# A change to a kernel

A Trainium2 kernel in Tile. Each change is traced through the code before it is run; then its result is given, and at the end why.

## The inputs

From the reference program:

~~~python
D_MODEL = 1024
BATCH = 1
SEQ = 512
DEPTH = 1
CHUNK = 64
D_BRANCH = D_MODEL // 2
D_CONV = D_BRANCH
CONV_WIDTH = 3
D_RWKV = D_BRANCH
RWKV_HEAD_DIM = 64
RWKV_HEADS = D_RWKV // RWKV_HEAD_DIM
DECAY_LORA = 64
AICL_LORA = 64
GATE_LORA = 128
MEM_LEN = 256
MEM_HEADS = 4
D_MEM = D_BRANCH
MEM_HEAD_DIM = D_MEM // MEM_HEADS
N_BRANCH = 3
D_IN_PROJ = 3 * D_CONV + 3 * D_RWKV + D_MEM
N_GROUPS = 8
EXPERTS_PER_GROUP = 8
N_EXPERTS = N_GROUPS * EXPERTS_PER_GROUP
TOP_K = 2
D_EXPERT = 512
ROUTE_BLOCK = 128
NORM_EPS = 1e-6
GN_EPS = 64e-5
kernel_name = "hybrid_conv_rwkv7_memxattn_hmoe_block"
~~~

The reference program's inputs, by name, type and shape:

~~~text
x: float32 [1, 512, 1024]
mem: float32 [1, 256, 1024]
g_mix: float32 [1, 1024]
g_mem: float32 [1, 1024]
w_in: float32 [1, 1024, 3584]
conv_w: float32 [1, 512, 3]
mu_rkv: float32 [1, 3, 512]
mu_wag: float32 [1, 3, 1024]
w_lora1: float32 [1, 1024, 64]
w_lora2: float32 [1, 64, 512]
w0: float32 [1, 512]
a_lora1: float32 [1, 1024, 64]
a_lora2: float32 [1, 64, 512]
a0: float32 [1, 512]
g_lora1: float32 [1, 1024, 128]
g_lora2: float32 [1, 128, 512]
k_k: float32 [1, 512]
k_a: float32 [1, 512]
r_k: float32 [1, 8, 64]
ln_x_w: float32 [1, 512]
ln_x_b: float32 [1, 512]
w_kv_mem: float32 [1, 1024, 1024]
w_branch: float32 [1, 3, 512, 1024]
w_gate: float32 [1, 1024, 3072]
b_gate: float32 [1, 3072]
w_o: float32 [1, 1024, 1024]
g_ffn: float32 [1, 1024]
w_router_group: float32 [1, 1024, 8]
b_router_group: float32 [1, 8]
w_router_expert: float32 [1, 1024, 64]
b_router_expert: float32 [1, 64]
w_exp_gate: float32 [1, 64, 1024, 512]
w_exp_up: float32 [1, 64, 1024, 512]
w_exp_down: float32 [1, 64, 512, 1024]
g_final: float32 [1024]
~~~

## The kernel

This version passes the check below. Parts that the changes do not touch are left out, as marked.

~~~python
# ... lines 1 to 5 stand in the diff
from concourse._compat import with_exitstack
F32 = mybir.dt.float32
F32R = mybir.dt.float32r
I32 = mybir.dt.int32
AF = mybir.ActivationFunctionType
OP = mybir.AluOpType
AX = mybir.AxisListType
BF = mybir.dt.bfloat16
PSUM = bass.MemoryType.PSUM
T, D, MEM = 512, 1024, 256
NT, ND = T // 128, D // 128
HD, C, NC = 64, 64, 8
DEC = 0.6065306597126334
EPS, GN_EPS = 1e-6, 64e-5
def _spans(widths):
    out, o = {}, 0
    for n, w in widths:
        out[n] = (o, o + w)
        o += w
    return out, o
_COLS = [("g_mix", 8), ("g_mem", 8), ("mu_wag", 24), ("conv_w", 12), ("mu_rkv", 12), ("w0", 4),
         ("a0", 4), ("k_k", 4), ("k_a", 4), ("r_k", 4), ("b_gate", 24), ("g_ffn", 8)]
# ... lines 28 to 34 stand in the diff
EV, OD = slice(0, 64), slice(64, 128)
@with_exitstack
def block_kernel(ctx, tc, I, out, dbg=None):
    nc = tc.nc
    const = ctx.enter_context(tc.tile_pool(name="const", bufs=1))
    pv = const.tile([128, NPV], F32, name="pv")
    nc.scalar.dma_start(pv, I["pv"])
    ident = const.tile([128, 128], F32, name="ident")
    nc.scalar.dma_start(ident, I["ident"])
    one = const.tile([128, 1], F32, name="one")
    nc.vector.memset(one, 1.0)
    def par(name, i=0, n=None):
        a, b = PV[name]
        return pv[:, a + i:(b if n is None else a + i + n)]
# ... lines 49 to 51 left out
    psum = ctx.enter_context(tc.tile_pool(name="psum", bufs=1, space=PSUM))
    pro = ctx.enter_context(ExitStack())
    keep = pro.enter_context(tc.tile_pool(name="keep", bufs=1))
    wpool = {"f": pro.enter_context(tc.tile_pool(name="wf", bufs=2))}
    def split(hi, lo, src):
        nc.scalar.activation(hi, src, AF.Copy)
        nc.vector.tensor_tensor(lo, src, f(hi), op=OP.subtract)
    def split_w(src, shape, tag="f"):
        wh = wpool[tag].tile([128] + shape, F32R, name="wh")
        wl = wpool[tag].tile([128] + shape, F32R, name="wl")
        nc.scalar.activation(wh, src, AF.Copy)
        cnt[0] += 1
        eng = nc.gpsimd if cnt[0] % 3 else nc.vector
        eng.tensor_tensor(wl, src, f(wh), op=OP.subtract)
        return wh, wl
    def mm3(ps, wh, wl, xh, xl, nk, first=True, last=True, skip=False):
        for k in range(nk):
# ... lines 69 to 83 stand in the diff
    keep2 = pro.enter_context(ExitStack())
    yk = keep2.enter_context(tc.tile_pool(name="yk", bufs=1))
    yr = [yk.tile([128, T], F32, name=f"yr{k}") for k in range(4)]
    hpool = pro.enter_context(ExitStack())
    wpool["r"] = hpool.enter_context(tc.tile_pool(name="wr", bufs=2))
    big = hpool.enter_context(tc.tile_pool(name="big", bufs=1))
    hh = big.tile([128, ND, T], F32R, name="hh")
    hl = big.tile([128, ND, T], F32R, name="hl")
    H1 = lambda k: hh[:, k]
    H2 = lambda k: hl[:, k]
    def norm_t(pool, src, n, g, th, tl):
        xs = pool.tile([128, n, D], F32, name="xs")
        ss = pool.tile([128, n], F32, name="ss")
        for t in range(n):
            nc.sync.dma_start(xs[:, t], src[t * 128:(t + 1) * 128])
        for t in range(n):
            junk = pool.tile([128, D], F32, name="junk")
            s = ss[:, t:t + 1]
            nc.scalar.activation(junk, xs[:, t], AF.Square, accum_out=s)
            nc.vector.tensor_scalar(s, s, 1.0 / D, EPS, op0=OP.mult, op1=OP.add)
            nc.vector.reciprocal(s, s)
            nc.scalar.activation(s, s, AF.Sqrt)
            nc.vector.tensor_scalar(xs[:, t], xs[:, t], s, None, op0=OP.mult)
        for k in range(ND):
            ps = psum.tile([128, n, 128], F32, name="pr", bufs=2)
            for t in range(n):
                nc.tensor.transpose(ps[:, t], xs[:, t, k * 128:(k + 1) * 128], ident)
            pf = ps.rearrange("p a b -> p (a b)")
            nc.scalar.activation(th[:, k], pf, AF.Copy, scale=par(g, k, 1))
            nc.vector.scalar_tensor_tensor(tl[:, k], pf, par(g, k, 1), f(th[:, k]), op0=OP.mult, op1=OP.subtract)
    with tc.tile_pool(name="xin", bufs=1) as xin:
        norm_t(xin, I["x"], NT, "g_mix", hh, hl)
    rw = hpool.enter_context(tc.tile_pool(name="rw", bufs=1))
    cst = rw.tile([128, NCC], F32, name="cst")
    nc.scalar.dma_start(cst, I["cst"])
    bones, mask_e, mask_o, strict, id2 = (cst[:, CC[n][0]:CC[n][1]] for n, _ in _CC)
    fil = hpool.enter_context(tc.tile_pool(name="fil", bufs=1))
    ym = [yk.tile([128, T], F32, name=f"ym{k}") for k in range(4)]
    with tc.tile_pool(name="att", bufs=1) as at:
        km = at.tile([128, 2, 4, MEM], F32R, name="km")
        vm = at.tile([128, 2, 2, 512], F32R, name="vm")
        with tc.tile_pool(name="mem", bufs=1) as mp:
            mh = mp.tile([128, ND, MEM], F32R, name="mh")
            ml = mp.tile([128, ND, MEM], F32R, name="ml")
            norm_t(mp, I["mem"], 2, "g_mem", mh, ml)
            for h in range(4):
                ps = acc_r("pr", MEM)
                dense(ps, I["w_k"][h], lambda k: mh[:, k], lambda k: ml[:, k], tag="r")
# ... lines 132 to 138 stand in the diff
                    ms = slice(m * 128, (m + 1) * 128)
                    nc.tensor.matmul(pvs[m], mh[:, k, ms], wh, start=k == 0, stop=False)
                    nc.tensor.matmul(pvs[m], mh[:, k, ms], wl, start=False, stop=False)
                    nc.tensor.matmul(pvs[m], ml[:, k, ms], wh, start=False, stop=k == ND - 1)
            for m in range(2):
                split(vm[:, 0, m], vm[:, 1, m], pvs[m])
        sc = 128.0 ** -0.5
        ah = at
        for h in range(4):
            q = ah.tile([128, 2, T], F32R, name="q", bufs=2)
            ps = acc_r("pr")
            dense(ps, I["w_in"][24 + h], H1, H2, tag="r")
# ... lines 151 to 153 left out
            for t2 in range(2):
                ps = psum.tile([128, 2, MEM], F32, name="pt", bufs=2)
                for i in range(2):
                    ts = slice((2 * t2 + i) * 128, (2 * t2 + i + 1) * 128)
# ... lines 158 to 160 left out
                nc.vector.tensor_reduce(s[:, 0], ps, axis=AX.X, op=OP.max)
                nc.vector.tensor_scalar(s[:, 0], s[:, 0], -sc, None, op0=OP.mult)
                for i in range(2):
                    nc.scalar.activation(P[:, 2 * t2 + i], ps[:, i], AF.Exp, scale=sc, bias=s[:, 0, i:i + 1],
# ... lines 165 to 169 left out
            for m in range(2):
                ps = acc_r("pr")
                for t in range(NT):
                    nc.tensor.transpose(ps[:, t * 128:(t + 1) * 128], P[:, t, m * 128:(m + 1) * 128], ident)
                split(PT[:, 0, m], PT[:, 1, m], ps)
            ps = acc_r("pr")
            hs = slice(h * 128, (h + 1) * 128)
            mm3(ps, lambda k: vm[:, 0, k, hs], lambda k: vm[:, 1, k, hs], lambda k: PT[:, 0, k], lambda k: PT[:, 1, k], 2)
            nc.scalar.activation(ym[h], ps, AF.Copy)
    tw = rw.tile([128, T], F32, name="tw")
    sgt = rw.tile([128, T], F32, name="sgt")
    w2 = rw.tile([128, 2, 512], F32, name="w2")
    nc.sync.dma_start(w2[0:64, 0], I["w_lora2"])
    nc.sync.dma_start(w2[64:128, 0], I["a_lora2"])
    nc.sync.dma_start(w2[:, 1], I["g_lora2"])
    with tc.tile_pool(name="lora", bufs=1) as lo:
        w1 = lo.tile([128, 8, 256], F32, name="w1")
        for nm, c0, n in (("w_lora1", 0, 64), ("a_lora1", 64, 64), ("g_lora1", 128, 128)):
            nc.sync.dma_start(w1[:, :, c0:c0 + n], I[nm].rearrange("(k p) c -> p k c", p=128))
        wq = lo.tile([128, 8, 256], F32, name="wq")
        mu = par("mu_wag").rearrange("p (i k) -> p i k", i=3)
        for i, (c0, n) in enumerate(((0, 64), (64, 64), (128, 128))):
            nc.vector.tensor_tensor(wq[:, :, c0:c0 + n], w1[:, :, c0:c0 + n],
                                    mu[:, i].unsqueeze(2).to_broadcast([128, 8, n]), op=OP.mult)
        nc.vector.tensor_tensor(w1, w1, wq, op=OP.subtract)
        for i in range(2):
            cs = slice(i * 128, (i + 1) * 128)
            ps = acc_r()
            dense_t(ps, wq[:, :, cs], H1, H2, tag="r")
            qs = lo.tile([128, 1 + T], F32, name="qs", bufs=2)
            nc.vector.memset(qs[:, 0:1], 0.0)
            nc.scalar.activation(qs[:, 1:], ps, AF.Copy)
            ps = acc_r()
            dense_t(ps, w1[:, :, cs], H1, H2, tag="r")
            if i == 0:
                nc.vector.tensor_tensor(tw, ps, qs[:, 0:T], op=OP.add)
                nc.scalar.activation(tw[0:64], tw[0:64], AF.Tanh)
            else:
                nc.vector.tensor_tensor(sgt, ps, qs[:, 0:T], op=OP.add)
                nc.scalar.activation(sgt, sgt, AF.Sigmoid)
    omu = rw.tile([128, 12], F32, name="omu")
    nc.vector.tensor_scalar(omu, par("mu_rkv"), -1.0, 1.0, op0=OP.mult, op1=OP.add)
    lnw = rw.tile([128, 4, HD], F32, name="lnw")
    lnb = rw.tile([128, 4, HD], F32, name="lnb")
    for nm, t in (("ln_x_w", lnw), ("ln_x_b", lnb)):
        v = I[nm].rearrange("o (q e j c) -> o q e j c", q=2, e=2, j=2)
        for e, rows in ((1, EV), (0, OD)):
            nc.scalar.dma_start(t[rows].rearrange("p (q j) c -> p q j c", q=2),
                                v[:, :, e].to_broadcast([64, 2, 2, HD]))
    def rwkv_pass(rp, ps_):
# ... lines 220 to 222 left out
        V = rp.tile([128, 2, 64 + T + 64], F32, name="V")
# ... lines 224 to 226 left out
        for j in range(2):
            p = 2 * ps_ + j
            def two(nm):
                t = rp.tile([128, 2, T], F32, name=nm, tag="b4", bufs=4)
                return t[:, 0], t[:, 1]
            r, kx = two("rk")
            for i, dst in ((1, kx), (0, r), (2, V[:, j, 64:64 + T])):
                ps = acc_r()
                dense(ps, I["w_in"][12 + 4 * i + p], H1, H2, tag="r")
                sh = rp.tile([128, 1 + T], F32, name="sh")
                nc.vector.memset(sh[:, 0:1], 0.0)
                nc.scalar.activation(sh[:, 1:], ps, AF.Copy, scale=par("mu_rkv", 4 * i + p, 1))
                nc.vector.scalar_tensor_tensor(dst, ps, omu[:, 4 * i + p:4 * i + p + 1], sh[:, 0:T],
                                               op0=OP.mult, op1=OP.add)
            sg, ai = two("sa")
# ... lines 242 to 251 left out
            for c in range(NC):
                cs = slice(c * C, c * C + C)
# ... lines 254 to 271 left out
            pb = psum.tile([128, NC], F32, name="pr", bufs=2)
# ... lines 273 to 288 left out
            for e, rows in ((0, EV), (1, OD)):
# ... lines 290 to 292 left out
                for c2 in range(NC // 2):
                    pt = psum.tile([128, 2, 256], F32, name="pt", bufs=2)
# ... lines 295 to 305 left out
        NB = 2 * NC
# ... lines 307 to 309 left out
        for b in range(4):
            rows = slice(32 * b, 32 * b + 32)
            o = (b % 2) * 32
            src = Uf[rows, :, o:o + 32].rearrange("s c t -> s t c")
# ... lines 314 to 329 left out
        for b in range(4):
            rows = slice(32 * b, 32 * b + 32)
# ... lines 332 to 338 left out
            pw = psum.tile([128, NB, 32], F32, name="pr", bufs=2)
# ... lines 340 to 342 left out
            pw = psum.tile([128, NB, 32], F32, name="pr", bufs=2)
# ... lines 344 to 350 left out
            pw = psum.tile([128, 2, 128], F32, name="pr", bufs=2)
# ... lines 352 to 363 left out
        for c in range(NC):
# ... lines 365 to 369 left out
            for e, rows, krows in HE:
                kr = slice(0, 128) if c else krows
                for j in range(2):
                    nc.tensor.matmul(pch[rows, 0, j], AR[kr, j, c, 3 * e], R[kr, j, e, 0], start=True, stop=True)
            nc.vector.tensor_copy(RH, pch[:, 0])
            for e, rows, _ in HE:
                for j in range(2):
                    nc.tensor.matmul(pch[rows, 1, j], Xt[rows, j * NC + c], RH[rows, j], start=True, stop=True)
            nc.vector.tensor_copy(R[EV, :, 0, 1], pch[EV, 1])
            nc.scalar.activation(R[OD, :, 1, 1], pch[OD, 1], AF.Copy)
            if c + 1 < NC:
                window(c + 1)
            for e, rows, _ in HE:
                for j in range(2):
                    o = pco[:, j] if e else pch[:, 2, j]
                    nc.tensor.matmul(o, E2[:, j, e, c], R[:, j, e, 1], start=True, stop=c == 0)
                    if c:
                        nc.tensor.matmul(o, AR[rows, j, c, 1:3].rearrange("p s t -> p (s t)"), R[rows, j, e, 0],
                                         start=False, stop=True)
            if c < NC - 1:
                nc.vector.tensor_copy(RV[c + 1][EV, :, 0, 0], pch[EV, 2])
                nc.scalar.activation(RV[c + 1][OD, :, 1, 0], pco[OD], AF.Copy)
            nc.vector.tensor_copy(Y[OD, c], pch[OD, 2])
            nc.scalar.activation(Y[EV, c], pco[EV], AF.Copy)
        st = rp.tile([128, 2, NC, 2], F32, name="st")
        Yq = rp.tile([128, NC, 2, HD], F32, name="Yq", tag="b4", bufs=4)
        bc = lambda a: a.unsqueeze(3).to_broadcast([128, NC, 2, HD])
        nc.vector.tensor_reduce(st[:, 0], Y, axis=AX.X, op=OP.add)
        nc.vector.tensor_scalar(st[:, 1], st[:, 0], 1.0 / HD, None, op0=OP.mult)
        nc.vector.tensor_tensor(Y, Y, bc(st[:, 1]), op=OP.subtract)
        nc.scalar.activation(Yq, Y, AF.Square)
        nc.vector.tensor_reduce(st[:, 0], Yq, axis=AX.X, op=OP.add)
        nc.vector.tensor_scalar(st[:, 1], st[:, 0], 1.0 / HD, GN_EPS, op0=OP.mult, op1=OP.add)
        nc.vector.reciprocal(st[:, 1], st[:, 1])
        nc.scalar.activation(st[:, 1], st[:, 1], AF.Sqrt)
        lw = lnw[:, 2 * ps_:2 * ps_ + 2].unsqueeze(1).to_broadcast([128, NC, 2, HD])
        lb = lnb[:, 2 * ps_:2 * ps_ + 2].unsqueeze(1).to_broadcast([128, NC, 2, HD])
        nc.gpsimd.tensor_tensor(bv, bv, lb, op=OP.add)
        nc.vector.tensor_tensor(Y, Y, bc(st[:, 1]), op=OP.mult)
        nc.vector.tensor_tensor(Y, Y, lw, op=OP.mult)
        nc.vector.tensor_tensor(Y, Y, bv, op=OP.add)
# ... lines 411 to 413 left out
        for i in range(2):
            m = 2 * ps_ + i
            ps = acc_r()
            ms = slice(i * 128, i * 128 + 128)
            mm3(ps, lambda k: g2h[:, ms], lambda k: g2l[:, ms], lambda k: sgh[:, 0], lambda k: sgh[:, 1], 1)
            nc.scalar.activation(yr[m], ps, AF.Copy)
        for half in range(2):
            ps = psum.tile([128, 4, 2, C], F32, name="pr", bufs=2)
            for c in range(4):
                nc.tensor.transpose(ps[:, c].rearrange("p e t -> p (e t)"),
                                    Y[:, half * 4 + c].rearrange("p j i -> p (j i)"), ident)
# ... lines 425 to 427 left out
    with tc.tile_pool(name="rp", bufs=1) as rp:
        rwkv_pass(rp, 0)
        rwkv_pass(rp, 1)
    def gate(n, m, dst):
        ps = acc_r("pf")
        dense(ps, I["w_gate"][8 * n + m], H1, H2)
        nc.scalar.activation(dst, ps, AF.Sigmoid, bias=par("b_gate", 8 * n + m, 1))
    def proj(n, m, yh, yl, g, first, eng=nc.gpsimd):
        ps = acc_r("pf")
        dense(ps, I["w_branch"][8 * n + m], lambda k: yh[k], lambda k: yl[k], 4)
        if first:
            nc.vector.tensor_tensor(z[m], ps, g, op=OP.mult)
        else:
            nc.vector.tensor_tensor(g, ps, g, op=OP.mult)
            eng.tensor_tensor(z[m], z[m], g, op=OP.add)
    def kept(nm, o, n=4, dt=F32R):
        return [keep.tile([128, T], dt, name=f"{nm}{k}", tag=f"y{o + k}") for k in range(n)]
    ych, ycl = kept("ych", 0), kept("ycl", 4)
    for ct in range(4):
        ps = acc_r("pf")
        dense(ps, I["w_in"][4 + ct], H1, H2)
        cu = fil.tile([128, T + 2], F32, name="cu")
        nc.vector.memset(cu[:, 0:2], 0.0)
        nc.scalar.activation(cu[:, 2:], ps, AF.Copy)
        ps = acc_r("pf")
        dense(ps, I["w_in"][8 + ct], H1, H2)
        nc.vector.tensor_tensor(cu[:, 2:], ps, cu[:, 2:], op=OP.mult)
        cv = fil.tile([128, T], F32, name="cv")
        nc.vector.tensor_scalar(cv, cu[:, 0:T], par("conv_w", ct, 1), None, op0=OP.mult)
        for i in (1, 2):
            nc.vector.scalar_tensor_tensor(cv, cu[:, i:i + T], par("conv_w", 4 * i + ct, 1), cv,
                                           op0=OP.mult, op1=OP.add)
        ps = acc_r("pf")
        dense(ps, I["w_in"][ct], H1, H2)
        nc.vector.tensor_tensor(cv, ps, cv, op=OP.mult)
        split(ych[ct], ycl[ct], cv)
    for m in range(ND):
        g = fil.tile([128, T], F32, name="g", bufs=2)
        gate(0, m, g)
        proj(0, m, ych, ycl, g, True)
    ymh, yml = kept("ymh", 0), kept("yml", 4)
    for k in range(4):
        split(ymh[k], yml[k], ym[k])
    for m in range(ND):
        g = fil.tile([128, T], F32, name="g", bufs=2)
        gate(2, m, g)
        proj(2, m, ymh, yml, g, False)
    G1 = kept("G1", 0, ND, F32)
    for m in range(ND):
# ... lines 477 to 502 stand in the diff
    def slot(shape):
        i = nload[0] % sum(RING)
        nload[0] += 1
        return ring[0 if i < RING[0] else 1 if i < RING[0] + RING[1] else 2].tile(shape, F32, name=f"w{i}")
    def wload(src, parts=1):
        w = slot([128, 4096])
        n = 4096 // parts
        ready.append(w)
        for i in range(parts):
            nc.sync.dma_start(w[:, i * n:i * n + n], src[:, i * n:i * n + n])
            yield
    def w_in_p(w, e):
        return w[e].rearrange("(p k) c -> p (k c)", p=128)
    def group_loads(g, parts=1):
        for n in ("w_exp_gate", "w_exp_up", "w_exp_down"):
            ld = [wload(w_in_p(I[n], 2 * g + a), parts) for a in range(2)]
            yield from zip(*ld) if g == NG - 1 else chain(*ld)
    def ahead(n):
# ... lines 521 to 533 stand in the diff
            yrl.append(yk.tile([128, T], F32R, name=f"yrl{k}", tag=f"yr{k - 1}"))
        yrh.append(yk.tile([128, T], F32R, name=f"yrh{k}", tag=f"ym{k}"))
        split(yrh[k], yrl[k], yr[k])
    for m in range(ND):
        proj(1, m, yrh, yrl, G1[m], False, nc.vector)
        if m:
            zl.append(keep.tile([128, T], F32R, name=f"zl{m}", tag=f"z{m - 1}"))
        zh += kept("zh", m, 1)
# ... lines 542 to 559 stand in the diff
        nc.scalar.activation(sq, ps, AF.Square)
        if m == 1:
            sr = tp.tile([128, 1], F32, name="sr", bufs=1)
            nc.scalar.activation(sr, sq[:, 0:1], AF.Sqrt)
        for t in range(NT):
            nc.tensor.matmul(lg[:, t, 0:72], x2t[:, t * 128:(t + 1) * 128], wr[:, m], start=m == 0 and t == 0,
                             stop=False, skip_group_check=True)
        if 0 < m < ND - 1:
            nc.gpsimd.tensor_tensor(sqs, sqs, sq, op=OP.add)
        if m >= ND - 2:
            s = sqs if m == ND - 2 else sq
            for t in range(NT):
                nc.tensor.matmul(lg[:, t, 72:73], s[:, t * 128:(t + 1) * 128], one, start=False,
                                 stop=m == ND - 1 and t == NT - 1, skip_group_check=True)
        pt = acc_r("pr")
# ... lines 575 to 595 stand in the diff
    nc.scalar.activation(rs, rs, AF.Sqrt)
    L = lp.tile([128, NT, 72], F32, name="L")
    for t in range(NT):
        V.scalar_tensor_tensor(L[:, t], lg[:, t, 0:72], rs[:, t:t + 1], rb, op0=OP.mult, op1=OP.add)
    def small(nm, *shape, dt=F32):
        return lp.tile([128] + list(shape), dt, name=nm)
    def last(a, n):
        return a.unsqueeze(len(a.shape)).to_broadcast(list(a.shape) + [n])
    dsc = desc.unsqueeze(1).to_broadcast([128, NT, 8])
    def argmax(nm, x):
        m = small(nm + "x", NT)
        V.tensor_reduce(m, x, axis=AX.X, op=OP.max)
        h = small(nm + "h", NT, 8)
        V.tensor_tensor(h, x, last(m, 8), op=OP.is_equal)
        V.tensor_tensor(h, h, dsc, op=OP.mult)
        i = small(nm + "i", NT)
        V.tensor_reduce(i, h, axis=AX.X, op=OP.max)
        V.tensor_tensor(h, h, last(i, 8), op=OP.is_equal)
# ... lines 614 to 616 left out
    pick = mo.tile([128, NT, 8, 8], F32, name="pick", tag="ht", bufs=2)
    V.tensor_tensor(pick, L[:, :, 8:72].rearrange("p t (g e) -> p t g e", e=8), last(og, 8), op=OP.mult)
    el = small("el", NT, 8)
    V.tensor_reduce(el, pick.rearrange("p t g e -> p t e g"), axis=AX.X, op=OP.add)
    m1, o1 = argmax("e1", el)
    el2 = small("el2", NT, 8)
    V.scalar_tensor_tensor(el2, o1, -3.0e38, el, op0=OP.mult, op1=OP.add)
    m2, o2 = argmax("e2", el2)
    O = small("O", 2, NT, 64, dt=BF)
    for i, o in enumerate((o1, o2)):
        V.tensor_tensor(O[:, i].rearrange("p t (g e) -> p t g e", e=8), last(og, 8),
                        o.unsqueeze(2).to_broadcast([128, NT, 8, 8]), op=OP.mult)
    A = small("A", NT, 64, dt=BF)
    V.tensor_tensor(A, O[:, 0], O[:, 1], op=OP.add)
    trib = small("trib", 128, dt=BF)
    nc.gpsimd.tensor_copy(trib, tri)
    oneb = small("oneb", 128, dt=BF)
    nc.gpsimd.memset(oneb, 1.0)
    pos = psum.tile([128, NT + 1, 64], F32, name="pos", tag="pco")
    for t in (NT, 0, 1, 2, 3):
        for u in range(min(t + 1, NT)):
            nc.tensor.matmul(pos[:, t], trib if u == t else oneb, A[:, u], start=u == 0, stop=u == min(t, NT - 1))
    comb = small("comb", 2, NT)
    eg = small("eg", NT, 8)
    V.tensor_tensor(eg, lg8, last(mg, 8), op=OP.subtract)
    nc.scalar.activation(eg, eg, AF.Exp)
    p2 = small("p2", NT)
    V.tensor_tensor(p2, m2, m1, op=OP.subtract)
    nc.scalar.activation(p2, p2, AF.Exp)
    sg_ = small("sgs", NT)
    V.tensor_reduce(sg_, eg, axis=AX.X, op=OP.add)
# ... lines 648 to 653 stand in the diff
    nc.gpsimd.memset(m64, -float(CAP))
    ge = small("ge", 64)
    V.tensor_scalar(ci, pos[:, NT], float(127 - CAP), None, op0=OP.add)
    V.tensor_scalar(nb[:, 1:], ci, -128, None, op0=OP.bitwise_and)
    V.tensor_tensor_scan(ge, m64.to_broadcast([128, 64]), nb[:, 0:64], float(NG * 128), OP.add, OP.add)
    pe = small("pe", NT, 64)
    V.tensor_tensor(pe, pos[:, 0:NT], e64.unsqueeze(1).to_broadcast([128, NT, 64]), op=OP.add)
    sv = small("sv", NT, 64)
# ... lines 662 to 732 stand in the diff
        nc.scalar.activation(o, acc[:, t], AF.Square, accum_out=s)
        nc.vector.tensor_scalar(s, s, 1.0 / D, EPS, op0=OP.mult, op1=OP.add)
        nc.vector.reciprocal(s, s)
        nc.scalar.activation(s, s, AF.Sqrt)
        if t < 1:
            nc.scalar.activation(o, acc[:, t], AF.Copy, scale=s)
            nc.gpsimd.tensor_tensor(o, o, gfin, op=OP.mult)
        for n in range(2):
            cs = slice(n * 512, n * 512 + 512)
# ... lines 742 to 749 stand in the diff
                for a, r in enumerate(rows):
                    nc.tensor.matmul(ps[r], xgt[:, k, r], w[a][:, k * 512:(k + 1) * 512],
                                     start=k == 0, stop=k == 7, skip_group_check=True)
# ... lines 753 to 767 stand in the diff
                for n in range(2):
                    nc.tensor.matmul(py[n][r], ht[:, k, r], wd[a][:, k * 1024 + n * 512:k * 1024 + n * 512 + 512],
                                     start=k == 0, stop=k == 3, skip_group_check=True)
        ys = []
        for n in range(2):
            yh = mo.tile([128, 512], F32R, name="yh", bufs=2)
            yl = mo.tile([128, 512], F32R, name="yl", bufs=2)
            nc.scalar.activation(yh, py[n], AF.Copy, scale=wcol)
            nc.vector.scalar_tensor_tensor(yl, py[n], wcol, f(yh), op0=OP.mult, op1=OP.subtract)
            ys.append((yh, yl))
        for t in range(NT):
            for n, (yh, yl) in enumerate(ys):
                pm = acc_r("pf")
                nc.tensor.matmul(pm, oh[:, t * 128:(t + 1) * 128], yh, start=True, stop=False)
                nc.tensor.matmul(pm, oh[:, t * 128:(t + 1) * 128], yl, start=False, stop=True)
                a = acc[:, t, n * 512:(n + 1) * 512]
# ... lines 784 to 822 stand in the diff
            V.tensor_tensor_scan(bs, one.to_broadcast([128, 65]), nb, 0.0, OP.mult, OP.add)
            V.tensor_scalar(bs, bs, 1.0 / 128, None, op0=OP.mult)
            for h in range(0, NO, 8):
                be = mo.tile([128, 8, 64], F32, name="be", tag="yl", bufs=2)
                V.tensor_tensor(be, bs[:, 1:65].unsqueeze(1).to_broadcast([128, 8, 64]), last(b16[:, h:h + 8], 64), op=OP.is_le)
                V.tensor_reduce(nof[:, h:h + 8], be, axis=AX.X, op=OP.add)
            V.tensor_scalar(nof[:, 0:NO], nof[:, 0:NO], 63.0, None, op0=OP.min)
            V.tensor_copy(nof[:, NO:NO + 1], bs[:, 64:65])
            V.tensor_copy(nov, nof)
def _tiles(w):
    import numpy as np
    k, n = w.shape[0] // 128, w.shape[1] // 128
    return np.ascontiguousarray(w.reshape(k, 128, n, 128).transpose(2, 1, 0, 3))
def _pack(inp):
    import numpy as np
    def nat(v):
        return v.reshape(-1, 128).T
    def pair(v):
        return v.reshape(-1, 2, 2, 2, 64).transpose(0, 1, 3, 2, 4).reshape(-1, 128).T
    cols = {
        "g_mix": nat(inp["g_mix"]), "g_mem": nat(inp["g_mem"]), "mu_wag": nat(inp["mu_wag"]),
        "conv_w": nat(inp["conv_w"].reshape(512, 3).T), "mu_rkv": pair(inp["mu_rkv"].reshape(3, 512)),
        "b_gate": nat(inp["b_gate"]), "g_ffn": nat(inp["g_ffn"]),
    }
    for n in ("w0", "a0", "k_k", "k_a", "r_k"):
        cols[n] = pair(inp[n].reshape(1, 512))
    return np.ascontiguousarray(np.concatenate([cols[n] for n, _ in _COLS], axis=1))
def _consts():
    import numpy as np
    p = np.arange(128)
    t = np.arange(64)
    s = (p % 64)[:, None]
# ... lines 855 to 866 stand in the diff
        "mask_o": np.concatenate([incl, one], 1),
        "strict": (s < t).astype(np.float32),
        "id2": (s == t).astype(np.float32),
    }
    return [np.ascontiguousarray(np.concatenate([c[n] for n, _ in cols], axis=1)) for cols in (_CC, _RC)]
_WHOLE = ("x", "mem", "w_lora1", "w_lora2", "a_lora1", "a_lora2", "g_lora1", "g_lora2", "ln_x_w", "ln_x_b", "g_ffn",
          "w_exp_gate", "w_exp_up", "w_exp_down")
def host_arrays(inputs):
    import numpy as np
    a = {n: np.asarray(v) for n, v in inputs.items()}
# ... lines 877 to 884 stand in the diff
    r["w_gate"] = _tiles(a["w_gate"][0])
    r["w_branch"] = np.concatenate([_tiles(b) for b in a["w_branch"][0]], axis=0)
    r["w_o"] = _tiles(a["w_o"][0])
    r["w_k"] = _tiles(a["w_kv_mem"][0][:, :512])
    r["w_v"] = np.ascontiguousarray(a["w_kv_mem"][0][:, 512:])
    for n in _WHOLE:
        r[n] = np.ascontiguousarray(a[n] if n in ("ln_x_w", "ln_x_b", "g_ffn") else a[n][0])
    r["w_r"] = np.ascontiguousarray(
        np.concatenate([a["w_router_group"][0], a["w_router_expert"][0]], axis=1).reshape(8, 128, 72).transpose(1, 0, 2))
    r["b_r"] = np.concatenate([a["b_router_group"], a["b_router_expert"]], axis=1)
    r["g_final"] = a["g_final"]
    return r
def kernel(**inputs):
    import concourse.bacc as bacc
    from concourse.bass_utils import run_bass_kernel_spmd
    nc = bacc.Bacc("TRN2", target_bir_lowering=False, num_devices=1)
    arrays, aps = {}, {}
    for n, a in host_arrays(inputs).items():
        arrays[f"in_{n}_dram"] = a
        aps[n] = nc.dram_tensor(f"in_{n}_dram", a.shape, mybir.dt.from_np(a.dtype), kind="ExternalInput").ap()
    out = nc.dram_tensor("out_0_dram", (1, T, D), F32, kind="ExternalOutput").ap()
# ... lines 906 to 909 left out
~~~

## The check

Each version is built for the chip and then run in the instruction-level simulator with its race detector on. The run must end, and the outputs must be finite and agree with the reference within bounds. A version can fail by a data race, a semaphore race, a deadlock, NaN or inf, wrong values, a read of memory that it has not written, or a refusal by the build. The simulator fills memory that was never written with NaN and refuses most reads of bytes that still belong to an earlier tile. Tile gives a tile its slot at its first write; tiles of one tag take their slots in the order in which the code first writes them, while other ready work may be reordered; a deadlock over slots is found when the kernel is built.

## Change 1, to the kernel above

~~~diff
--- before.py
+++ after.py
@@ -1,5 +1,5 @@
 from contextlib import ExitStack
-from itertools import chain
+from itertools import chain, islice
 import concourse.bass as bass
 import concourse.tile as tile
 from concourse import mybir
@@ -28,7 +28,7 @@
 PV, NPV = _spans(_COLS)
 _CC = [("bones", 128), ("mask_e", 128), ("mask_o", 128), ("strict", 64), ("id2", 64)]
 CC, NCC = _spans(_CC)
-_RC = [("iota", 128), ("tri", 128), ("e64", 64), ("desc", 8), ("tokid", 8)]
+_RC = [("iota", 128), ("tri", 128), ("e64", 64), ("desc", 8), ("b16", 16)]
 RC, NRC = _spans(_RC)
 NG, NO = 32, 16
 CAP = 64
@@ -69,15 +69,16 @@
             for i, (w, x) in enumerate(((wh, xh), (wh, xl), (wl, xh))):
                 nc.tensor.matmul(ps, w(k), x(k), start=first and k == 0 and i == 0,
                                  stop=last and k == nk - 1 and i == 2, skip_group_check=skip)
-    def dense_t(ps, t, xh, xl, nk=8, tag="f", first=True):
+    def dense_t(ps, t, xh, xl, nk=8, tag="f", first=True, last=True, skip=False):
         for k0 in range(0, nk, 4):
             wh, wl = split_w(t[:, k0:k0 + 4], [4, 128], tag)
             mm3(ps, lambda k: wh[:, k], lambda k: wl[:, k], lambda k: xh(k0 + k), lambda k: xl(k0 + k), 4,
-                first=first and k0 == 0, last=k0 + 4 == nk, skip=not first)
+                first=first and k0 == 0, last=last and k0 + 4 == nk, skip=skip)
     def dense(ps, src, xh, xl, nk=8, tag="f", first=True):
-        t = wpool[tag].tile([128, nk, 128], F32, name="wsrc")
-        nc.sync.dma_start(t, src)
-        dense_t(ps, t, xh, xl, nk, tag, first)
+        for k0 in range(0, nk, 4):
+            t = wpool[tag].tile([128, 4, 128], F32, name="wsrc", bufs=4)
+            nc.sync.dma_start(t, src[:, k0:k0 + 4])
+            dense_t(ps, t, lambda k: xh(k0 + k), lambda k: xl(k0 + k), 4, tag, first and k0 == 0, k0 + 4 == nk, not first)
     def acc_r(nm="pr", n=T):
         return psum.tile([128, n], F32, name=nm, bufs=2)
     z = [keep.tile([128, T], F32, name=f"z{m}") for m in range(ND)]
@@ -132,7 +133,7 @@
                 split(km[:, 0, h], km[:, 1, h], ps)
             pvs = [acc_r("pr"), acc_r("pr")]
             for k in range(ND):
-                wv = wpool["r"].tile([128, 512], F32, name="wv", tag="wsrc")
+                wv = wpool["r"].tile([128, 512], F32, name="wv", tag="wsrc", bufs=4)
                 nc.sync.dma_start(wv, I["w_v"][k * 128:(k + 1) * 128])
                 wh, wl = split_w(wv, [512], "r")
                 for m in range(2):
@@ -477,26 +478,20 @@
         gate(1, m, G1[m])
     hpool.close()
     late = ctx.enter_context(tc.tile_pool(name="late", bufs=1, side="right"))
-    acc = late.tile([128, NT, D], F32, name="acc")
-    sid = late.tile([128, 64], F32, name="sid")
-    b16 = sid[:, 48:64]
     nb = late.tile([128, 65], I32, name="nb")
-    nc.scalar.dma_start(sid, I["sid"])
     gft = late.tile([128, 8], F32, name="gft")
     nc.scalar.dma_start(gft, I["g_ffn"].rearrange("o (p k) -> p (o k)", p=128))
     rc = late.tile([128, NRC], F32, name="rc")
     nc.scalar.dma_start(rc, I["rc"])
-    iota, tri, e64, desc, tokid = (rc[:, RC[n][0]:RC[n][1]] for n, _ in _RC)
-    tokid = tokid.rearrange("p (t i) -> p t i", i=2)
+    iota, tri, e64, desc, b16 = (rc[:, RC[n][0]:RC[n][1]] for n, _ in _RC)
     rb = late.tile([128, 72], F32, name="rb")
     nc.scalar.dma_start(rb, I["b_r"].to_broadcast([128, 72]))
-    NB = NG + NO
-    idx = late.tile([128, NB], I32, name="idx")
-    wsl = late.tile([128, 2, NB], F32, name="wsl")
+    identb = late.tile([128, 128], BF, name="identb")
+    nc.vector.tensor_copy(identb, ident)
     nov = late.tile([128, NO + 1], I32, name="nov")
-    dram = ctx.enter_context(tc.tile_pool(name="dram", bufs=1, space=bass.MemoryType.DRAM))
-    x2d = dram.tile([T, D], F32, name="x2d")
-    RING = (7, 1, 1)
+    sl = late.tile([128, 2, NT], F32, name="sl")
+    vals = late.tile([128, 2, NT, 6], BF, name="vals")
+    RING = (6, 1, 1)
     ring = [ctx.enter_context(tc.tile_pool(name="ringa", bufs=1, side="right"))]
     nload = [0]
     ready = []
@@ -521,13 +516,8 @@
         for _ in range(n):
             next(first)
     first = chain(group_loads(0, 4), group_loads(1, 4))
-    tq = ExitStack()
-    tpa = tq.enter_context(tc.tile_pool(name="tpa", bufs=2, side="right"))
-    wr = tpa.tile([128, ND, 72], F32, name="wr", bufs=1)
-    nc.scalar.dma_start(wr, I["w_r"])
-    nc.vector.tensor_tensor(wr, wr, par("g_ffn").unsqueeze(2).to_broadcast([128, ND, 72]), op=OP.mult)
-    yrl = [tpa.tile([128, T], F32R, name="yrl0", bufs=1)]
-    zl = [tpa.tile([128, T], F32R, name="zl0", bufs=1)]
+    yrl = [late.tile([128, T], F32R, name="yrl0", tag="acc")]
+    zl = [late.tile([128, T], F32R, name="zl0", tag="l2")]
     yrh, zh = [], []
     for k in range(4):
         if k:
@@ -542,18 +532,24 @@
         split(zh[m], zl[m], z[m])
         ahead(1)
     keep2.close()
+    acc = late.tile([128, NT, D], F32, name="acc", tag="acc")
+    xb = ctx.enter_context(tc.tile_pool(name="xb", bufs=1, side="right"))
+    xb = [xb.tile([128, NT, ND, 128], BF, name=f"xb{i}") for i in range(3)]
     tp = pro.enter_context(tc.tile_pool(name="tp", bufs=2))
+    wr = tp.tile([128, ND, 72], F32, name="wr", bufs=1)
+    nc.scalar.dma_start(wr, I["w_r"])
+    nc.vector.tensor_tensor(wr, wr, par("g_ffn").unsqueeze(2).to_broadcast([128, ND, 72]), op=OP.mult)
     sqs = tp.tile([128, T], F32, name="sqs", bufs=1)
     lg = psum.tile([128, NT, 80], F32, name="lg", tag="pc")
     for m in range(ND):
-        xs = tpa.tile([128, NT, 128], F32, name="xs")
-        nc.scalar.dma_start(xs, I["x"].rearrange("(t p) d -> p t d", p=128)[:, :, m * 128:m * 128 + 128])
+        xs = wpool["f"].tile([128, NT, 128], F32, name="xs", tag="wsrc", bufs=4)
+        nc.sync.dma_start(xs, I["x"].rearrange("(t p) d -> p t d", p=128)[:, :, m * 128:m * 128 + 128])
         ps = acc_r("pf")
         for t in range(NT):
             nc.tensor.matmul(ps[:, t * 128:(t + 1) * 128], xs[:, t], ident, is_transpose=True,
                              start=t == 0, stop=False, skip_group_check=True)
         dense(ps, I["w_o"][m], lambda k: zh[k], lambda k: zl[k], first=False)
-        ahead(3 if m < 4 else 2)
+        ahead(2)
         x2t = tp.tile([128, T], F32, name="x2t")
         nc.scalar.activation(x2t, ps, AF.Copy)
         sq = sqs if m == 0 else tp.tile([128, T], F32, name="sq")
@@ -575,21 +571,20 @@
         for t in range(NT):
             nc.tensor.transpose(pt[:, t * 128:(t + 1) * 128], x2t[:, t * 128:(t + 1) * 128], ident)
         nc.vector.tensor_copy(acc[:, :, m * 128:m * 128 + 128], pt.rearrange("p (t c) -> p t c", t=NT))
-        if m % 4 == 3:
-            cs = slice(m // 4 * 512, m // 4 * 512 + 512)
-            nc.scalar.dma_start(x2d.rearrange("(t p) d -> p t d", p=128)[:, :, cs], acc[:, :, cs])
+        ptv = pt.rearrange("p (t q k) -> p t k q", t=NT, k=ND)
+        xv = [x[:, :, :, 16 * m:16 * m + 16] for x in xb]
+        d = tp.tile([128, NT, ND, 16], F32, name="d", bufs=1)
+        nc.scalar.activation(xv[0], ptv, AF.Copy)
+        nc.vector.tensor_tensor(d, ptv, xv[0], op=OP.subtract)
+        nc.scalar.activation(xv[1], d, AF.Copy)
+        nc.vector.tensor_tensor(xv[2], d, xv[1], op=OP.subtract)
     pro.close()
-    tq.close()
     mo = ctx.enter_context(tc.tile_pool(name="mo", bufs=1))
-    srow = mo.tile([128, 2, T], F32, name="srow")
     lat = ExitStack()
     lp = lat.enter_context(tc.tile_pool(name="lat", bufs=1))
     ring.append(ctx.enter_context(tc.tile_pool(name="ringb", bufs=1, side="right")))
     ahead(4)
     V = nc.vector
-    xg = [mo.tile([128, D], F32, name=f"xg{i}") for i in range(2)]
-    for i in range(2):
-        nc.gpsimd.memset(xg[i], 0.0)
     rs = lp.tile([128, NT], F32, name="rs")
     V.tensor_scalar(rs, lg[:, :, 72], 1.0 / D, EPS, op0=OP.mult, op1=OP.add)
     V.reciprocal(rs, rs)
@@ -648,6 +643,14 @@
     V.scalar_tensor_tensor(comb[:, 0], p2, 1.0, sg_, op0=OP.add, op1=OP.mult)
     V.reciprocal(comb[:, 0], comb[:, 0])
     V.tensor_tensor(comb[:, 1], comb[:, 0], p2, op=OP.mult)
+    d = small("d", 2, NT, 2)
+    V.tensor_copy(d[:, :, :, 0], comb)
+    V.tensor_copy(d[:, :, :, 1], rs.unsqueeze(1).to_broadcast([128, 2, NT]))
+    vv = vals.rearrange("p i t (c j) -> p i t c j", j=3)
+    for j in range(3):
+        V.tensor_copy(vv[:, :, :, :, j], d)
+        if j < 2:
+            V.tensor_tensor(d, d, vv[:, :, :, :, j], op=OP.subtract)
     ci = small("ci", 64, dt=I32)
     nc.gpsimd.memset(nb[:, 0:1], 0)
     m64 = small("m64", 1)
@@ -662,71 +665,41 @@
     V.scalar_tensor_tensor(sv, pos[:, 0:NT], float(CAP), ge.unsqueeze(1).to_broadcast([128, NT, 64]),
                            op0=OP.is_ge, op1=OP.mult)
     V.tensor_tensor(sv, sv, pe, op=OP.add)
-    sl = small("sl", 2, NT)
     Os = mo.tile([128, 2, NT, 64], F32, name="Os", tag="ht", bufs=2)
     V.tensor_tensor(Os, O, sv.unsqueeze(1).to_broadcast([128, 2, NT, 64]), op=OP.mult)
     V.tensor_reduce(sl, Os, axis=AX.X, op=OP.add)
-    si = small("si", 2, NT, dt=I32)
-    sp = small("sp", 2, NT, dt=I32)
-    sq_ = small("sq_", 2, NT, dt=I32)
-    V.tensor_copy(si, sl)
-    V.tensor_scalar(sp, si, 127, None, op0=OP.bitwise_and)
-    V.tensor_scalar(sq_, si, 7, None, op0=OP.logical_shift_right)
-    tabi = psum.tile([128, 2, NB], F32, name="tabi", tag="pt", bufs=2)
-    Qs, eqs = [], []
-    for i in range(2):
-        Q = mo.tile([128, NT, 128], BF, name="Q", tag="hid", bufs=2)
-        V.tensor_tensor(Q, iota.unsqueeze(1).to_broadcast([128, NT, 128]), last(sp[:, i], 128), op=OP.is_equal)
-        eq = lp.tile([128, NT, NB], BF, name="eq", bufs=2)
-        V.tensor_tensor(eq, iota[:, 0:NB].unsqueeze(1).to_broadcast([128, NT, NB]), last(sq_[:, i], NB), op=OP.is_equal)
-        Rb = lp.tile([128, NT, 2, NB], BF, name="Rb", bufs=2)
-        V.tensor_tensor(Rb, eq.unsqueeze(2).to_broadcast([128, NT, 2, NB]), last(tokid, NB), op=OP.mult)
-        for t in range(NT):
-            nc.tensor.matmul(tabi.rearrange("p a b -> p (a b)"), Q[:, t], Rb[:, t].rearrange("p a b -> p (a b)"),
-                             start=i == 0 and t == 0, stop=i == 1 and t == NT - 1)
-        Qs.append(Q)
-        eqs.append(eq)
-    ihi = small("ihi", NB)
-    V.tensor_scalar(ihi, tabi[:, 0], 1.0, None, op0=OP.subtract)
-    idx2 = small("idx2", 2, dt=I32)
-    V.tensor_tensor(idx2, tabi[:, 1, 0:2], ihi[:, 0:2], op=OP.add)
-    V.tensor_tensor(idx, tabi[:, 1], ihi, op=OP.add)
-    def gather(i, col):
-        nc.gpsimd.indirect_dma_start(out=xg[i], out_offset=None, in_=x2d[:, :],
-                                     in_offset=bass.IndirectOffsetOnAxis(ap=col, axis=0),
-                                     bounds_check=T - 1, oob_is_err=False)
-    for g in range(2):
-        gather(g, idx2[:, g:g + 1])
-    tab = psum.tile([128, 2, NB], F32, name="tab", tag="pt", bufs=2)
-    for i in range(2):
-        Qf = mo.tile([128, NT, 128], F32, name="Qf", tag="yh", bufs=2)
-        nc.scalar.activation(Qf, Qs[i], AF.Copy)
-        Rm = mo.tile([128, NT, 2, NB], F32, name="Rm", tag="xgt", bufs=2)
-        V.tensor_tensor(Rm[:, :, 0], eqs[i], last(comb[:, i], NB), op=OP.mult)
-        V.tensor_tensor(Rm[:, :, 1], eqs[i], last(rs, NB), op=OP.mult)
-        for t in range(NT):
-            nc.tensor.matmul(tab.rearrange("p a b -> p (a b)"), Qf[:, t], Rm[:, t].rearrange("p a b -> p (a b)"),
-                             start=i == 0 and t == 0, stop=i == 1 and t == NT - 1)
-    V.tensor_copy(wsl, tab)
-    for i in range(2):
-        ps = acc_r("pr")
-        for t in range(NT):
-            nc.tensor.transpose(ps[:, t * 128:(t + 1) * 128], sl[:, i, t:t + 1].to_broadcast([128, 128]), ident)
-        nc.scalar.activation(srow[:, i], ps, AF.Copy)
     lat.close()
     ring.append(ctx.enter_context(tc.tile_pool(name="ringc", bufs=1)))
-    def transposed(src, n, nm, bufs, scale=None):
-        dst = mo.tile([128, n, 128], F32, name=nm, bufs=bufs)
-        v = src.rearrange("s (p k) -> s k p", k=n)
-        for k4 in range(0, n, 4):
+    oe = late.tile([128, 2, NT, 128], BF, name="oe", tag="l2")
+    iotab = iota.unsqueeze(1).to_broadcast([128, NT, 128])
+    def select(at, base):
+        oT = mo.tile([128, NT, 128], BF, name="oT", bufs=2)
+        sg = mo.tile([128, 2, NT], F32, name="sg", bufs=2)
+        V.tensor_scalar(sg, at, base, None, op0=OP.subtract)
+        for i in range(2):
+            V.tensor_tensor(oe[:, i], iotab, last(sg[:, i], 128), op=OP.is_equal)
+        V.tensor_tensor(oT, oe[:, 0], oe[:, 1], op=OP.add)
+        xgt = mo.tile([128, ND, 128], F32, name="xgt", bufs=2)
+        for k4 in range(0, ND, 4):
             ps = psum.tile([128, 4, 128], F32, name="pt", bufs=2)
             for k in range(4):
-                nc.tensor.transpose(ps[:, k], v[:, k4 + k], ident)
-            if scale is None:
-                nc.scalar.activation(dst[:, k4:k4 + 4], ps, AF.Copy)
-            else:
-                nc.vector.tensor_tensor(dst[:, k4:k4 + 4], ps, last(scale[:, k4:k4 + 4], 128), op=OP.mult)
-        return dst
+                for t in range(NT):
+                    for j, x in enumerate(xb):
+                        nc.tensor.matmul(ps[:, k], x[:, t, k4 + k], oT[:, t], start=t == 0 and j == 0,
+                                         stop=t == NT - 1 and j == 2)
+            V.tensor_tensor(xgt[:, k4:k4 + 4], ps, last(gft[:, k4:k4 + 4], 128), op=OP.mult)
+        ps = psum.tile([128, 6], F32, name="pf", bufs=2)
+        for i in range(2):
+            for t in range(NT):
+                nc.tensor.matmul(ps, oe[:, i, t], vals[:, i, t], start=i == 0 and t == 0, stop=i == 1 and t == NT - 1)
+        wr = mo.tile([128, 2], F32, name="wr", bufs=2)
+        V.tensor_reduce(wr, ps.rearrange("p (c j) -> p c j", j=3), axis=AX.X, op=OP.add)
+        oh = mo.tile([128, T], F32R, name="oh", bufs=2)
+        ps = acc_r("pf")
+        for t in range(NT):
+            nc.tensor.matmul(ps[:, t * 128:(t + 1) * 128], oT[:, t], identb, start=True, stop=True)
+        nc.scalar.activation(oh, ps, AF.Copy)
+        return xgt, wr[:, 0:1], wr[:, 1:2], oh
     def norm(t, gfin):
         o = slot([128, D])
         s = mo.tile([128, 1], F32, name="s", bufs=4)
@@ -742,8 +715,8 @@
             if t >= 1:
                 nc.vector.scalar_tensor_tensor(o[:, cs], acc[:, t, cs], s, gfin[:, cs], op0=OP.mult, op1=OP.mult)
             nc.sync.dma_start(out[t * 128:(t + 1) * 128, cs], o[:, cs])
-    def mlp(i, wg, wu, wd, wcol, rcol, sidc, rows, gfin=None):
-        xgt = transposed(xg[i], 8, "xgt", 2, gft)
+    def mlp(sel, wg, wu, wd, rows, gfin=None):
+        xgt, wcol, rcol, oh = sel
         pg, pu = (psum.tile([128, 512], F32, name=nm) for nm in ("pc", "pco"))
         for ps, w in ((pg, wg), (pu, wu)):
             for k in range(8):
@@ -753,15 +726,15 @@
         hid = mo.tile([128, 512], F32, name="hid", bufs=2)
         nc.scalar.activation(hid, pg, AF.Silu, scale=rcol)
         nc.vector.scalar_tensor_tensor(hid, pu, rcol, hid, op0=OP.mult, op1=OP.mult)
-        ht = transposed(hid, 4, "ht", 2)
+        ht = mo.tile([128, 4, 128], F32, name="ht", bufs=2)
+        ps = psum.tile([128, 4, 128], F32, name="pt", bufs=2)
+        for k in range(4):
+            nc.tensor.transpose(ps[:, k], hid.rearrange("s (p k) -> s k p", k=4)[:, k], ident)
+        nc.scalar.activation(ht, ps, AF.Copy)
         if gfin is not None:
             sr = mo.tile([128, 1], F32, name="sr")
             nc.scalar.activation(sr, hid[:, 0:1], AF.Square)
             nc.scalar.activation(sr, sr, AF.Sqrt)
-        oh = mo.tile([128, T], F32R, name="oh", bufs=2)
-        ot = mo.tile([128, T], F32, name="ot", tag="yl", bufs=2)
-        nc.vector.tensor_scalar(ot, srow[:, 0], sidc, None, op0=OP.is_equal)
-        nc.vector.scalar_tensor_tensor(oh, srow[:, 1], sidc, ot, op0=OP.is_equal, op1=OP.add)
         py = [psum.tile([128, 512], F32, name="pr", bufs=2) for n in range(2)]
         for k in range(4):
             for a, r in enumerate(rows):
@@ -784,39 +757,35 @@
                 nc.vector.tensor_tensor(a, a, pm, op=OP.add)
             if gfin is not None:
                 norm(t, gfin)
-    def overflow(i):
+    def overflow():
         n_over = nc.values_load(nov[0:1, NO:NO + 1], min_val=0, max_val=NO)
-        cur = mo.tile([128, 1], F32, name="cur")
-        nc.vector.tensor_copy(cur, sid[:, NG:NG + 1])
+        at = mo.tile([128, 2, NT], F32, name="at")
+        V.tensor_scalar(at, sl, 128.0 * NG, None, op0=OP.subtract)
         with tc.For_i(0, n_over, 1):
             e = nc.values_load(nov[0:1, 0:1], engines=[mybir.EngineType.SP], min_val=0, max_val=63)
-            gather(i, idx[:, NG:NG + 1])
             for n in ("w_exp_gate", "w_exp_up", "w_exp_down"):
                 for _ in wload(I[n][bass.ds(e, 1)].rearrange("o (p k) c -> p (o k c)", p=128)):
                     pass
-            mlp(i, *[[w] for w in ready[6:]], wsl[:, 0, NG:NG + 1], wsl[:, 1, NG:NG + 1], cur, (slice(0, 128),))
-            del ready[6:]
-            nc.vector.tensor_scalar(cur, cur, 128.0, None, op0=OP.add)
-            for tab_, lo, hi in ((idx, NG, NB), (wsl, NG, NB), (nov, 0, NO)):
-                tab_ = tab_ if len(tab_.shape) == 3 else tab_.unsqueeze(1)
-                sh = mo.tile([128, tab_.shape[1], NO], tab_.dtype, name=f"sh{lo}{tab_.shape[1]}")
-                nc.vector.tensor_copy(sh[:, :, 0:NO - 1], tab_[:, :, lo + 1:hi])
-                nc.vector.tensor_copy(tab_[:, :, lo:hi - 1], sh[:, :, 0:NO - 1])
+            mlp(select(at, 0.0), *[[w] for w in ready[5:]], (slice(0, 128),))
+            del ready[5:]
+            nload[0] -= 3
+            V.tensor_scalar(at, at, 128.0, None, op0=OP.subtract)
+            sh = mo.tile([128, NO], I32, name="sh")
+            V.tensor_copy(sh[:, 0:NO - 1], nov[:, 1:NO])
+            V.tensor_copy(nov[:, 0:NO - 1], sh[:, 0:NO - 1])
     HALF = (slice(0, 64), slice(64, 128))
     for g in range(NG):
-        i = g % 2
-        if g > 1:
-            gather(i, idx[:, g:g + 1])
-        for _ in first if g == 1 else group_loads(g, 4 if g == NG - 1 else 1) if g else ():
+        loads = () if g == 0 else first if g == 1 else group_loads(g, 4 if g == NG - 1 else 1)
+        if g == NG // 2:
+            loads = list(islice(loads, 5)) and loads
+            overflow()
+        for _ in loads:
             pass
         if g == NG - 1:
             gfin = slot([128, D])
             nc.sync.dma_start(gfin, I["g_final"].unsqueeze(0).to_broadcast([128, D]))
-        if g == NG // 2:
-            overflow(1 - i)
         w, ready[:6] = ready[:6], []
-        mlp(i, w[0:2], w[2:4], w[4:6], wsl[:, 0, g:g + 1], wsl[:, 1, g:g + 1], sid[:, g:g + 1], HALF,
-            gfin if g == NG - 1 else None)
+        mlp(select(sl, 128.0 * g), w[0:2], w[2:4], w[4:6], HALF, gfin if g == NG - 1 else None)
         if g == 0:
             bs = mo.tile([128, 65], F32, name="bs", tag="oh", bufs=2)
             nof = mo.tile([128, NO + 1], F32, name="nof")
@@ -855,12 +824,10 @@
     incl = (s <= t).astype(np.float32)
     one = np.ones((128, 64), np.float32)
     rows = {
-        "iota": p, "e64": 64 * t, "desc": 8 - np.arange(8),
+        "iota": p, "e64": 64 * t, "b16": np.arange(16), "desc": 8 - np.arange(8),
     }
     c = {n: np.broadcast_to(v.astype(np.float32), (128, len(v))) for n, v in rows.items()}
     c["tri"] = (p[:, None] < p[None]).astype(np.float32)
-    c["tokid"] = np.stack([np.broadcast_to(128 * np.arange(4), (128, 4)), np.broadcast_to(p[:, None] + 1, (128, 4))],
-                          axis=2).reshape(128, 8).astype(np.float32)
     c |= {
         "bones": ((p // 64)[:, None] == (p // 64)[None]).astype(np.float32),
         "mask_e": np.concatenate([one, incl], 1),
@@ -877,8 +844,6 @@
     r = {"pv": _pack(a)}
     r["cst"], r["rc"] = _consts()
     r["ident"] = np.eye(128, dtype=np.float32)
-    r["sid"] = np.concatenate([128 * np.arange(48)[None] + np.arange(128)[:, None],
-                               np.broadcast_to(np.arange(16), (128, 16))], axis=1).astype(np.float32)
     w = a["w_in"][0]
     rkv = w[:, 1536:3072].reshape(1024, 3, 2, 2, 2, 64).transpose(0, 1, 2, 4, 3, 5).reshape(1024, 1536)
     r["w_in"] = _tiles(np.concatenate([w[:, :1536], rkv, w[:, 3072:]], axis=1))
~~~

### Trace

1. The hunks in order.
- `islice` import; `_RC` swaps `tokid` (8) for `b16` (16).
- `dense_t` gains `last`, `skip`; `dense` loads halves `[128,4,128]` into `wsrc`, `bufs=4`; `wv` follows.
- `late`: `sid`, `idx`, `wsl` go, and so does the DRAM tile `x2d`; `identb`, `sl`, `vals` come; `RING` becomes (6,1,1).
- `tpa` goes; `yrl0` shares tag `acc`, `zl0` shares tag `l2`.
- New `xb` (3 × bf16 `[128,4,8,128]`); `wr` in `tp`; `xs` in `wsrc` by `nc.sync`; `ahead(2)`.
- Each m splits `pt` into `xb`; the router builds `vals`; index tables and gathers go.
- `select` replaces `transposed(xg)` and `srow`; `mlp` takes its result.
- `overflow` shifts `at` and `nov`, runs after 5 loads and rewinds `nload`.
- Host: `sid` gone, `b16` added.

2. Is the accumulation in `dense` still one group? For nk=8, k0=0 passes first=True, last=False; k0=4 passes first=False, last=True. Inside `dense_t` nk is 4, so its `k0` is 0 and `k0 + 4 == nk` holds. The outer lambda adds 0, then 4, and is called before the loop moves on. Start falls on product 0 and stop on product 23. With `proj`, nk=4, one trip does both. With `w_o`, first=False throughout, skip=True, and the transpose at t==0 starts the bank. The direct LoRA calls use defaults over nk=8. This is consistent.

3. `wsrc` costs 4 × 2048 = 8192 bytes, as 2 × 4096 did. `xs` is 2048 bytes. The order per m is xs, half, half; each is released by its transposes or its split. No later tile is needed to release an earlier one.

4. Do shared tags overwrite live data? `yrl0` is read by `proj(1, m, ...)`, all eight traced before `acc` is first written by `nc.vector.tensor_copy(acc[...])`. The `acc` slot takes the maximum, 16384 bytes. `zl0` is read by the last `w_o` dense (m=7); `oe`, also 2048 bytes, is first written in `select`. Both handovers follow the last read.

5. Do loads reach a ring pool before it exists? Group 0 has 6 loads × 4 parts. `ahead(1)` eight times gives 8 steps and `ahead(2)` eight times 16; 24 steps end exactly on load 5's last part, slots 0 to 5 in `ringa`. `ahead(4)` stands after `ringb` is appended: load 6, slot 6. Load 7 comes at g==1, after `ringc`. The count fits.

6. Space, in bytes.
- `late`: 16384+2048+260+32+1376+288+256+68+32+96 = 20840. `ringa` 98304, `xb` 24576.
- Router stage: `tp` 2304+2048+4096+4096+4+2048 = 14596; `keep` 32768; `wf` 16384; printed `const` 980. Sum 208448.
- Expert stage: `mo` holds ht 4096, oT 2048, xgt 8192, oh, hid, yh, yl 4096 each, small tiles about 264: 30984. With `ringb` and `ringc` 32768, `late`, `ringa`, `xb` and `const`: 208452.
The Trainium skill gives about 208 KiB usable, 212992. About 4540 remain, more than padding of these small tiles to 32 bytes takes. The older `proj` stage summed higher (210908). It fits.

7. Is `xb` laid out as the weights want? Expert weights use feature 8p+k. `ptv` maps column 8q+k of block m to [t,k,q], and `xv` writes columns 16m+q. Block 0 fills 0–15, block 3 fills 48–63, block 7 fills 112–127. Feature 128m+8q+k is 8(16m+q)+k, so it agrees and every byte is written. `d` is taken from `ptv` minus xv[0], then minus xv[1]; three bf16 parts carry the fp32 value to about its full mantissa. ScalarE and VectorE both read the `pt` bank; the skill's PSUM page forbids simultaneous access, and Tile serializes same-bank pairs of engines within a tensor. Each VectorE subtraction has only one PSUM input. No gap here.

8. Does `select` pick the right slots? `sg` is `sl` − 128g, compared with iota 0..127. For g=0, 16 and 31 the bases are 0, 2048 and 3968, matching the old `sid` columns. A token with both experts in one block has two ones in different columns of `oT`. `x[:, t, k4+k]` stationary against `oT[:, t]` yields [feature, slot], 12 products per k. Each k finishes before the next k's start; clearing the bank's bits keeps earlier data, as the skill's PSUM page states, and nobody adds to finished columns. `gft` scales per (p,k).

9. Weights: `vals[..., 3c+j]` receives three parts of comb (c=0) and rs (c=1), both final by then. The `[128,6]` product runs 8 matmuls in one group; the reduce over j yields wcol and rcol, fp32 output. Empty slots get 0, so Silu sees 0. `oT[:, t]` times `identb` gives [slot, token], and `identb` is written before that. All pairs are bf16 with bf16, outputs fp32 in PSUM; `sl` and `vals` sit in `late`, so `lat.close()` spares them. PSUM tags pr, pt, pf at two banks, pc and pco at one: eight.

10. Does rewriting the single `oe` race with PE? Select g+1 writes `oe[:, i]` while select g's weight matmuls may be pending. It is one tracked tile, so Tile gives the write its wait on those reads. `oT`, `xgt`, `oh` rotate over two. `bs` uses tag `oh` between g=0 and g=1 and its readers precede the next need. No cycle forms.

11. Overflow at g=16: nload is 96; five steps of parts=1 take slots 0–4. The loop's three take 5, 6, 7, last held by group 15, whose reads are traced before. `ready[5:]` is exactly these three. After `nload[0] -= 3` it is 101, so group 16's sixth load takes slot 5, after the loop. `at` starts at `sl` − 4096 and falls by 128 per trip: trip 0 picks 4096–4223, trip 1 the next block. `nov` shifts by one through `sh`, column NO untouched; the trip's `e` was loaded before. The trips match the old `cur` and `sidc`.

12. Last group: loads 186–191 in slots 2–7, `gfin` slot 0, `norm` slots 1–4. Slots 2–4 hold gate and up weights, read before `norm` of that group; down weights in 6 and 7 do not collide. Group 30's slots 0 and 1 finish earlier.

13. Removed names (`sid`, `idx`, `wsl`, `srow`, `xg`, `x2d`, `tokid`) have no printed use left; `b16` is 0..15 from `rc`, whose order comes from `_RC`. Pools on the right open as late, ringa, xb, ringb and none closes out of order.

14. The riskiest new accesses are the reused `oe` tile and the overflow's slots 5–7. Tracked reads of one tile close the first, and the counts of step 11 with `del ready[5:]` close the second. Space is tight but below the earlier peak. No fault followed from any step, so the forecast is that the version passes.

Verdict before the run: it passes the check (chance of passing: 86 in 100).

### Result

The version passed the check.

## Why change 1 passed

A near version deadlocked:

~~~text
DeadlockException: Deadlock detected!
Tile w0_9643 (needed by I-9617, BassTileLoopBlock from kernel.py::764) is waiting for a slot of tag 'w0' (without tag= or offset=, a tile's tag is its name) of pool 'ringa' (bufs=1); all of that tag's slots are held by w0_9589.
Tile w1_10079 (needed by I-10080, InstDMACopy from kernel.py::507) is waiting for a slot of tag 'w1' (without tag= or offset=, a tile's tag is its name) of pool 'ringa' (bufs=1); all of that tag's slots are held by w1_9591.
[cut]
~~~

From that version to this one:

~~~diff
--- before.py
+++ after.py
@@ -1,4 +1,4 @@
 from contextlib import ExitStack
-from itertools import chain
+from itertools import chain, islice
 import concourse.bass as bass
 import concourse.tile as tile
@@ -767,6 +767,7 @@
                 for _ in wload(I[n][bass.ds(e, 1)].rearrange("o (p k) c -> p (o k c)", p=128)):
                     pass
-            mlp(select(at, 0.0), *[[w] for w in ready[6:]], (slice(0, 128),))
-            del ready[6:]
+            mlp(select(at, 0.0), *[[w] for w in ready[5:]], (slice(0, 128),))
+            del ready[5:]
+            nload[0] -= 3
             V.tensor_scalar(at, at, 128.0, None, op0=OP.subtract)
             sh = mo.tile([128, NO], I32, name="sh")
@@ -775,11 +776,13 @@
     HALF = (slice(0, 64), slice(64, 128))
     for g in range(NG):
-        for _ in first if g == 1 else group_loads(g, 4 if g == NG - 1 else 1) if g else ():
+        loads = () if g == 0 else first if g == 1 else group_loads(g, 4 if g == NG - 1 else 1)
+        if g == NG // 2:
+            loads = list(islice(loads, 5)) and loads
+            overflow()
+        for _ in loads:
             pass
         if g == NG - 1:
             gfin = slot([128, D])
             nc.sync.dma_start(gfin, I["g_final"].unsqueeze(0).to_broadcast([128, D]))
-        if g == NG // 2:
-            overflow()
         w, ready[:6] = ready[:6], []
         mlp(select(sl, 128.0 * g), w[0:2], w[2:4], w[4:6], HALF, gfin if g == NG - 1 else None)
~~~

The change could most easily have broken at `overflow()`, whose loop borrows three weight slots in the middle of group 16. The ring has `sum(RING)` = 8 slots, and `nload` is 96 when group 16 starts.

Here five loads take 96 to 100, slots 0 to 4. The loop takes 101 to 103, slots 5, 6 and 7. Their last holders are loads 93 to 95 of group 15, all of whose readers stand earlier. `nload[0] -= 3` then gives the sixth load number 101, slot 5 again, after the loop.

The near version issued all six loads first, slots 0 to 5, so the loop needed 6, 7 and 0. Slot 0 held group 16's first gate weights, which only the `mlp` after the loop reads. The message shows this: `w0_9643`, needed by the loop block I-9617, waits for `w0_9589` (likely load 96). The second line fits load 105, slot 1, waiting behind load 97 (likely), since the group 16 `mlp` cannot pass the loop.

The rule: a slot is freed only after its last reader, and a loop cannot wait for a reader placed behind it that cannot pass the loop. The slot wait comes from the message, the order from the code. The near version gave no program, so it never reached a chip; this version on a chip is not run.

The trace in hindsight. Step 11 decided it: its counts 96, slots 0 to 4, then 5, 6, 7, and 101 recount correctly, and they are the real reason the loop never needs a slot that group 16 still holds. It did not work out the alternative of six loads.

Step 7 is false in "Each VectorE subtraction has only one PSUM input": the first, `ptv` minus `xv[0]`, has one, while `d` minus `xv[1]` has none.

The space sums of step 6 recount to 208448, 208452 and 210908. The pass settles that the build finds room. The pass also settles, for the simulator, the reuse of `oe` in step 10.

To carry over. When a loop borrows slots from a ring of single-buffer tags, count which slots its loads land on and check that no current holder is still read after the loop; count again for the load that follows it.
